# A change to a kernel

A Trainium2 kernel in raw Bass. Each change is traced through the code before it is run; then its result is given, and at the end why.

## The inputs

From the reference program:

~~~python
D_MODEL = 1024
BATCH = 1
SEQ = 2048
DEPTH = 2
GRID_W = 64
CTX_LEN = 256
D_MIX = 1024
FOUR_GROUPS = 4
FOUR_DIM = 64
D_FOUR = FOUR_GROUPS * FOUR_DIM
NA_HEADS = 6
NA_HEAD_DIM = 64
D_NA = NA_HEADS * NA_HEAD_DIM
NA_KH = 8
NA_KW = 16
GLA_HEADS = 4
GLA_DK = 48
GLA_DV = 96
D_GLA_K = GLA_HEADS * GLA_DK
D_GLA_V = GLA_HEADS * GLA_DV
GLA_RANK = 16
GLA_TAU = 16.0
GLA_CHUNK = 64
ROPE_BASE = 10000.0
EPS = 1e-6
IN_SIZES = (D_FOUR, D_FOUR, D_NA, D_NA, D_NA, D_NA, D_GLA_K, D_GLA_K, D_GLA_V, D_GLA_V, GLA_RANK, GLA_RANK)
D_IN = sum(IN_SIZES)
IN_SPLITS = tuple(int(s) for s in np.cumsum(IN_SIZES)[:-1])
_first_inputs = first_inputs
_narrow_inputs = first_inputs
DEPTH_2 = 1
N_HEADS = 8
HEAD_DIM = 64
ATTN_WIDTH = N_HEADS * HEAD_DIM
DILATIONS = ((128, 1), (512, 4), (2048, 16))
BLK = 128
ROPE_THETA = 10000.0
GMLP_GROUPS = 4
GMLP_WIDTH = D_MODEL // 2
GMLP_GROUP_DIM = GMLP_WIDTH // GMLP_GROUPS
CHUNK = 128
IN_COLS = 4 * ATTN_WIDTH + 3 * GMLP_WIDTH
def setup_inputs(seed=0):
    out = dict(first_inputs(seed))
    for name, value in second_inputs(seed + 1).items():
        if name != "x":
            out[name + "_2"] = value
    return out
def setup_inputs(seed=0):
    import zlib
    import numpy as np
    out = dict(_drawn_inputs(seed))
    spreads = {}
    factors = {'ctx': 3.016,
     'q_norm_2': 8.0,
     'k_norm_2': 8.0,
     'ln_v_g_2': 5.587,
     'ln_v_b_2': 6.109,
     'b_spatial_2': 2.918,
     'g_ple_2': 2.861,
     'b_ple_gate_2': 2.991}
    for name, (base, spread) in spreads.items():
        noise = np.random.default_rng([zlib.crc32(name.encode()), seed]).standard_normal(out[name].shape)
        drawn = base * np.exp(spread * noise) if base else spread * noise
        out[name] = __import__('jax').numpy.asarray(drawn.astype(out[name].dtype))
    for name, factor in factors.items():
        out[name] = (out[name] * factor).astype(out[name].dtype)
    return out
~~~

## The kernel

This version passes the check below. Parts that the changes do not touch are left out, as marked.

~~~python
import math
import numpy as np
import concourse.bass as bass
from concourse import mybir
from contextlib import contextmanager
F32 = mybir.dt.float32
F32R = mybir.dt.float32r
I32 = mybir.dt.int32
ALU = mybir.AluOpType
ACT = mybir.ActivationFunctionType
AX = mybir.AxisListType
D = 1024
KC = D // 128
LX, LC = 2048, 256
LT = LX + LC
NT = LT // 128
NX = LX // 128
DEPTH = 2
EPS = 1e-6
D_FOUR, D_NA, D_GK, D_GV = 256, 384, 192, 384
# ... lines 21 to 24 left out
GH, GDK, GDV, RANK, CH = 4, 48, 96, 16, 64
NCH = LT // CH
CM = 12
TM = 1024 + D_NA + D_GV
# ... lines 29 to 35 left out
class Phase:
    def __init__(self, nc, name):
        self.nc, self.name = nc, name
    def sb(self, name, shape, dt=F32):
        return self.nc.alloc_sbuf_tensor(f"{self.name}_{name}", list(shape), dt)
# ... lines 41 to 62 left out
        cs = P.sb("cs", [128, KC, 2])
# ... lines 64 to 115 left out
                    nc.vector.tensor_tensor(keep["scale"][:, :, s], tp[:, 16 + s:32:2], nw[:, :], ALU.mult)
# ... lines 117 to 277 left out
def project_tm(P, nc, hT, w, dst, widths, funcs, tiles, heads=None, spatial=None):
    n_chunks, width = len(funcs), max(widths)
    at = [sum(tiles[:c]) for c in range(n_chunks + 1)]
# ... lines 281 to 385 left out
class Neighbourhood:
    def __init__(self, P, last):
        self.last = last
# ... lines 389 to 394 left out
        self.q_in, self.k_in, self.pad_ok, self.pad_in, self.pad_out, self.t_in, self.z_ok = [P.sem(s) for s in (
            "q_in", "k_in", "pad_ok", "pad_in", "pad_out", "t_in", "tz_ok")]
# ... lines 397 to 414 left out
    def scale(self, nc, pool):
# ... lines 416 to 419 left out
    def bias(self, nc, dve):
# ... lines 421 to 432 left out
def fourier_phase(nc, l, io, keep, na):
    with phase(nc, f"four{l}") as P:
# ... lines 435 to 445 left out
        fx_in, w_in, d1_in, d2_in, w2_mm, w2_ok, ab_mm, ab_dve, ab_act, y_mm, y_ev, o_mm, o_ev = [P.sem(s) for s in (
# ... lines 447 to 450 left out
        o_out = [P.sem(f"o_out{j}") for j in range(3)]
# ... lines 452 to 454 left out
        NO = 16 if na.last else 16 + 2
        with nc.Block() as block:
# ... lines 457 to 475 left out
            def _(pool):
                na.clear(nc, pool)
                na.scale(nc, pool)
                for n in range(NO):
                    pool.wait_ge(o_ev, n + 1)
                    if n < 16:
                        dst = io["mix"][0:LX, 0:256].rearrange("(a b c) d -> b a c d", a=16, b=16)[n, :, :, :]
# ... lines 483 to 557 left out
def neighbourhood_phase(nc, l, io, keep, na):
    with phase(nc, f"na{l}") as P:
# ... lines 560 to 569 left out
        ops, otp = P.ps("ops"), P.ps("otp")
        (v_in, s_mm, m_ok, e_ok, ta_mm, tb_mm, ta_ev, tb_ev, pv_mm, ot_ev, back_mm, pz_ok, o_ev) = [P.sem(s) for s in (
            "v_in", "s_mm", "m_ok", "e_ok", "ta_mm", "tb_mm", "ta_ev", "tb_ev", "pv_mm", "ot_ev", "back_mm", "pz_ok", "o_ev")]
        o_out = [P.sem(f"o_out{j}") for j in range(2)]
        tiles = []
# ... lines 575 to 592 left out
        with nc.Block() as block:
# ... lines 594 to 623 left out
                        last = nc.tensor.transpose(tpa[0:nk, j * 128:(j + 1) * 128], s_sb[n % 3][:, c0:c0 + nk], keep["ident"][:, :])
# ... lines 625 to 629 left out
                            last = nc.tensor.transpose(tpb[0:nk, j * 128:(j + 1) * 128], s_sb[n % 3][:, c0:c0 + nk], keep["ident"][:, :])
# ... lines 631 to 649 left out
                    nc.tensor.transpose(ops[:, c * 128:(c + 1) * 128], ot[p % 2][:, :], keep["ident"][:, :]).then_inc(back_mm, 1)
# ... lines 651 to 667 left out
            def _(dve):
                def softmax_max(n):
# ... lines 670 to 676 left out
                    if inner:
                        nc.vector.tensor_tensor_reduce(out=ss[:, 0:wl + 256], in0=ps[:, 0:wl + 256], in1=ti[:, h, :], scale=-1.0,
                                                       scalar=HIGHEST, op0=ALU.add, op1=ALU.min, accum_out=m[:, 1:2]).then_inc(m_ok, 1)
                        return
                    if nr:
                        bias = t2[:, h, b0:b0 + nr, :].rearrange("p r c -> p (r c)")
                        nc.vector.tensor_tensor_reduce(out=ss[:, 0:wl], in0=ps[:, 0:wl], in1=bias, scale=-1.0, scalar=HIGHEST,
                                                       op0=ALU.add, op1=ALU.min, accum_out=m[:, 0:1])
# ... lines 685 to 696 left out
                def out(i):
                    dve.wait_ge(back_mm, NPT * (i + 1))
                    dve.wait_ge(e_ok, NA_H * (i + 1))
                    if i >= 2:
                        dve.wait_ge(o_out[i % 2], 16 * (i // 2))
                    nc.vector.reciprocal(rd[:, i % 2, :], st[:, i % 2, :, 3])
                    dve.drain()
                    nc.vector.tensor_tensor(o[i % 2][:, :].rearrange("p (h d) -> p h d", d=64),
                                            ops[:, 0:D_NA].rearrange("p (h d) -> p h d", d=64),
                                            rd[:, i % 2, :, None].to_broadcast([128, NA_H, 64]), ALU.mult).then_inc(o_ev, 1)
# ... lines 707 to 719 left out
            def _(act):
                def exps(n):
# ... lines 722 to 727 left out
                    act.activation(s_sb[n % 3][:, 0:w], s_sb[n % 3][:, 0:w], ACT.Exp, scale=-1.0, bias=m[:, 1:2],
                                   accum_out=m[:, 3:4]).then_inc(e_ok, 1)
                def values_out(p):
                    act.wait_ge(pv_mm, p + 1)
                    if p >= 2:
                        act.wait_ge(back_mm, p - 1)
                    act.activation(ot[p % 2][:, :], otp[:, 0:128], ACT.Copy).then_inc(ot_ev, 1)
                exps(0)
                for n in range(NU):
                    if n + 1 < NU:
                        exps(n + 1)
                    if n % 2 and n >= 2:
                        values_out(n // 2 - 1)
                    act.wait_ge(tb_mm, n + 1)
                    if n >= 4:
                        act.wait_ge(pv_mm, n // 2 - 1)
                    ks = key_tiles(units[n][0])
                    last = act.activation(pt[n // 2 % 2][:, n % 2, 4:6, :], tpb[:, 0:256].rearrange("p (a b) -> p a b", b=128), ACT.Copy)
                    if ks[-1][2] == 64:
                        last = act.activation(pt[n // 2 % 2][0:64, n % 2, 6, :], tpb[0:64, 256:384], ACT.Copy)
# ... lines 748 to 966 stand in the diff
                            for d in range(2):
                                c, nx = order[d][s], order[d][s + 1]
                                nc.vector.scalar_tensor_tensor(S[:, d, nx, :], S[:, d, c, :], eb[:, d, c:c + 1],
                                                               ups[c % 2][i % 2][:, (s - steps[0]) * GDV:(s - steps[0] + 1) * GDV],
# ... lines 971 to 1027 stand in the diff
                     io["x"][t * 128:(t + 1) * 128, :] if t < NX else io["ctx"][(t - NX) * 128:(t - NX + 1) * 128, :])
    last_layer = l == DEPTH - 1
    NXB = 5 if last_layer else 3
    with phase(nc, f"out{l}") as P:
        raw = [P.sb(f"raw{k}", [128, D]) for k in range(KC)]
        w = Split(P.sb, "w", [128, KC, D])
        gate = P.sb("gate", [128, 2, D])
        gw = P.sb("gw", [128, GH, GDV])
        mx = [P.sb(f"mx{j}", [128, D]) for j in range(2)]
        gt = [P.sb(f"gt{j}", [128, D]) for j in range(2)]
        x = [P.sb(f"x{j}", [128, D]) for j in range(NXB)]
        mT = [Split(P.sb, f"mT{j}", [128, KC, 128]) for j in range(2)]
        y = P.sb("y", [128, D])
        sq = P.sb("sq", [128, GH, GDV])
        ss = P.sb("ss", [128, 2, 2, GH])
# ... lines 1043 to 1056 left out
        with nc.Block() as block:
            @block.sync
            def _(sp):
                for s in range(2):
                    sp.dma_start(gate[:, s, :], bcast_rows(io["gates"][s, :], D)).then_inc(w_in, 16)
                for h in range(GH):
                    sp.dma_start(gw[:, h, :], io["gla_norm_w"][l:l + 1, :].to_broadcast([128, GDV])).then_inc(w_in, 16)
                if last_layer:
                    sp.dma_start(wrow[:, :], bcast_rows(io["norm_f"], D)).then_inc(wrow_in, 16)
                for t in range(NO):
# ... lines 1067 to 1070 left out
                    sp.dma_start(mx[t % 2][:, :], io["mix"][rows, :]).then_inc(ld[t % 2], 16)
                    sp.dma_start(gt[t % 2][:, :], io["ztm"][rows, 0:D]).then_inc(ld[t % 2], 16)
# ... lines 1073 to 1079 left out
            def _(pool):
                for k in range(1, KC, 2):
                    pool.wait_ge(w_hi, k + 1)
                    nc.gpsimd.tensor_tensor(w.lo[:, k, :], raw[k][:, :], w.hi[:, k, :].bitcast(F32), ALU.subtract).then_inc(w_pool, 1)
                for t in range(NO):
                    pool.wait_ge(x_ok, t + 1)
                    pool.dma_start(io["xres"][t * 128:(t + 1) * 128, :], x[t % NXB][:, :]).then_inc(xo[t % NXB], 16)
                for j in range(NXB):
                    pool.wait_ge(xo[j], 16 * ((NO + NXB - 1 - j) // NXB))
            @block.vector
            def _(dve):
                def mixed(t):
                    j = t % 2
                    g = mx[j][:, 640:1024].rearrange("p (h d) -> p h d", d=GDV)
# ... lines 1094 to 1096 left out
                    nc.vector.tensor_reduce(ss[:, j, 0, :], sq[:, :, :], AX.X, ALU.add).then_inc(ss_ok, 1)
# ... lines 1098 to 1106 left out
                def taken(t):
# ... lines 1108 to 1111 left out
                    for i in range(2):
                        if i:
                            dve.wait_ge(t_act, t + 1)
                        src = tp[j][i][:, :].rearrange("p (a b) -> p a b", b=128)
# ... lines 1116 to 1207 left out
class HeadNormRope:
    def __init__(self, P, nc, io, keep):
        self.nc, self.io, self.keep = nc, io, keep
# ... lines 1211 to 1223 left out
         self.pp_ok) = [P.sem(s) for s in ("cst_in", "red_ok", "sc_ok", "sq_ok", "ss_ok", "sr_ok", "n_ok", "y_dve",
                                           "y_pool", "pp_ok")]
    def load(self, sp):
        io = self.io
        for dst, src in ((self.pos_i[:, :], io["positions"]), (self.inv[:, :], bcast_rows(io["inv_freq"], 32)),
                         (self.wqk[:, 0, :], bcast_rows(io["q_norm"], HD)), (self.wqk[:, 1, :], bcast_rows(io["k_norm"], HD))):
# ... lines 1230 to 1250 left out
        for w, (turn, add) in enumerate(((0.25, math.pi / 2), (0.0, 0.0))):
# ... lines 1252 to 1271 left out
    def act(self, act, u, bank):
# ... lines 1273 to 1277 left out
        act.activation(self.ss[:, j, 1, :], self.ss[:, j, 0, :], ACT.Sqrt, scale=1.0 / HD,
                       bias=self.keep["eps"][:, 0:1]).then_inc(self.sr_ok, 1)
# ... lines 1280 to 1319 left out
        self.nc, self.io, self.keep = nc, io, keep
# ... lines 1321 to 1323 left out
        self.cst_in, self.sd_ok, self.sr_ok, self.v_ok = [P.sem(s) for s in ("ln_in", "sd_ok", "ln_sr", "v_ok")]
# ... lines 1325 to 1350 left out
class FinalWeights:
# ... lines 1352 to 1363 left out
    def load_gate(self, sp, io, k):
        src = io["w_ple_gate"][k * 128:(k + 1) * 128, :] if k < KC else io["w_ple_proj"][(k - KC) * 128:(k - KC + 1) * 128, :]
# ... lines 1366 to 1371 left out
def branch_phase(nc, io, keep, fw):
# ... lines 1373 to 1381 left out
    with phase(nc, "br") as P:
# ... lines 1383 to 1393 left out
        S = [[P.ps(f"S{h}{j}") for j in range(2)] for h in range(2)]
        T = [P.ps(f"T{a}") for a in range(2)]
# ... lines 1396 to 1419 left out
        with nc.Block() as block:
# ... lines 1421 to 1505 left out
                        last = nc.tensor.transpose(O[:, c:c + 128], ot[s % 2][:, a, :], keep["ident"][:, :])
# ... lines 1507 to 1530 left out
            def _(dve):
                def maxima(s):
# ... lines 1533 to 1536 left out
                    c0 = 128 * halves(n)[0]
# ... lines 1538 to 1546 left out
                def take(s, a):
# ... lines 1548 to 1550 left out
                    src = T[a][:, :].rearrange("p (a b) -> p a b", b=128)
# ... lines 1552 to 1567 left out
            def _(act):
                def taken(u):
                    t = u // 2
                    act.wait_ge(x_mm, u + 1)
                    if u % 2:
                        dst, src = kT[:, :, :, 8 * t:8 * t + 8], T[1][:, :].rearrange("p (a m c) -> p a c m", m=8, c=16)
# ... lines 1574 to 1586 left out
                def values_out(s):
                    act.wait_ge(pv_mm, s + 1)
                    if s >= 2:
                        act.wait_ge(back_mm, s - 1)
                    act.activation(ot[s % 2][:, :, :], OT[:, 0:256].rearrange("p (a b) -> p a b", b=128), ACT.Copy).then_inc(ot_ev, 1)
# ... lines 1592 to 1605 left out
def mixed_phase(nc, io, keep, fw):
    with phase(nc, "mo") as P:
# ... lines 1608 to 1620 left out
        TD, TE, SG = P.ps("TD"), P.ps("TE"), P.ps("SG")
        (cst_in, wsT_mm, wsT_ok, ed_ok, ex_ok, sg_mm, sg_ev, mx_ok, t_mm, hi_act, t_ev, o_mm, h_ok, sq_ok) = [P.sem(n) for n in (
            "cst_in", "wsT_mm", "wsT_ok", "ed_ok", "ex_ok", "sg_mm", "sg_ev", "mx_ok", "t_mm", "hi_act", "t_ev", "o_mm", "h_ok", "sq_ok")]
# ... lines 1624 to 1691 left out
                    last = nc.tensor.transpose(TD[:, g * 128:(g + 1) * 128], ws[:, g, :], keep["ident"][:, :])
# ... lines 1693 to 1801 left out
def last_phase(nc, io, keep, fw):
    with phase(nc, "fin") as P:
# ... lines 1804 to 1814 left out
        TD, TE, TP = P.ps("TD"), P.ps("TE"), P.ps("TP")
        hi = lambda k: fw.wo.hi[:, k, :] if k < KC else fw.wo.lo[:, k - KC, :]
        lo = lambda k: fw.wo.lo[:, k + 2, :] if k < KC - 2 else wl[:, k - KC + 2, :]
        (cst_in, rs_ok, r_ok, w_hi, w_dve, w_pool, hn_ok, t_mm, p_mm, hi_act, t_ev, g_mm, pl_mm, gb_ok, sg_ok, out_ok) = [P.sem(n) for n in (
            "cst_in", "rs_ok", "r_ok", "w_hi", "w_dve", "w_pool", "hn_ok", "t_mm", "p_mm", "hi_act", "t_ev", "g_mm", "pl_mm",
            "gb_ok", "sg_ok", "out_ok")]
# ... lines 1821 to 1856 left out
                        last = nc.tensor.transpose(TP[:, k * 128:(k + 1) * 128], pl[t % 2][:, k * 128:(k + 1) * 128], keep["ident"][:, :])
# ... lines 1858 to 1998 left out
    last = l == DEPTH - 1
# ... lines 2000 to 2020 left out
def program(nc, io):
    keep = {
        "ident": nc.alloc_sbuf_tensor("ident", [128, 128], F32),
        "eps": nc.alloc_sbuf_tensor("eps", [128, 1], F32),
        "shift": nc.alloc_sbuf_tensor("shift", [128, KC, 2], F32),
        "scale": nc.alloc_sbuf_tensor("scale", [128, KC, 2], F32),
# ... lines 2027 to 2044 left out
    at = np.cumsum((0,) + sizes)
# ... lines 2046 to 2057 left out
    wa = np.zeros((DEPTH, 64, 256), np.float32)
    wa[:, 0:RANK] = heads_padded(f("w_alpha_fwd"))
    wa[:, 32:32 + RANK] = heads_padded(f("w_alpha_bwd"))
    ba = np.stack([heads_padded(f("b_alpha_fwd")), heads_padded(f("b_alpha_bwd"))], 1)
    ba = ba.reshape(DEPTH, 4, 128).transpose(0, 2, 1)
# ... lines 2063 to 2106 left out
    cs, sn, perm = np.zeros((128, LX)), np.zeros((128, LX)), np.zeros((128, 128))
# ... lines 2108 to 2118 left out
    t["chunk_start"] = np.tile((np.arange(LT) % CH != 0).astype(f4), (128, 1))
    s_, t_ = np.arange(128)[:, None], np.arange(128)[None, :]
    same = (s_ // CH) == (t_ // CH)
# ... lines 2122 to 2132 left out
    io = {n: nc.dram_tensor(f"in_{n}", v.shape, mybir.dt.from_np(v.dtype), kind="ExternalInput").ap()
          for n, v in arrays.items()}
# ... lines 2135 to 2137 left out
        io[n] = nc.dram_tensor(f"scr_{n}", s, F32, kind="ExternalOutput" if n in debug else "Internal").ap()
# ... lines 2139 to 2148 left out
~~~

## The check

Each version is built for the chip and then run in the instruction-level simulator with its race detector on. The run must end, and the outputs must be finite and agree with the reference within bounds. A version can fail by a data race, a semaphore race, a deadlock, NaN or inf, wrong values, a read of memory that it has not written, or a refusal by the build. The simulator fills memory that was never written with NaN and refuses most reads of bytes that still belong to an earlier tile. The race detector takes semaphore waits and drains, with what follows from them, as order. Queue order serves between TensorE's matmuls and transposes, except in the row-tile case below; on another engine it does not order a compute instruction's write after an earlier compute instruction's read, whatever the distance. It also counts as data races, when nothing orders them, two engines on one PSUM bank and 32-partition quadrant, reads included; two matmuls from different row tiles of one tiling mode into one bank and quadrant; and two Pool instructions in which different Q7 cores both read or both write the same 16 partitions, the cores being counted from each operand's start partition. A wait on an engine's compute instruction covers its earlier compute instructions. Most reads of SBUF or PSUM bytes last written under another tensor's name are refused, padding included.

## Change 1, to the kernel above

~~~diff
--- before.py
+++ after.py
@@ -748,219 +748,264 @@
                     last.then_inc(tb_ev, 1)
                 values_out(NP - 1)
 def gla_phase(nc, l, io, keep):
-    NCC = LC // CH
     last_layer = l == DEPTH - 1
     NO = NX if last_layer else NT
     LQ = LX if last_layer else LT
     fwd = list(range(LX // CH, NCH)) + list(range(LX // CH))
     order = [fwd, list(range(NCH - 1, LX // CH - 1, -1)) + list(range(LX // CH - 1, -1, -1))]
     TT = [(i * 512, min(512, LT - i * 512)) for i in range((LT + 511) // 512)]
+    NG = 2 * len(TT)
+    KG = (NT + 3) // 4
     with phase(nc, f"gla{l}") as P:
         perm = P.sb("perm", [128, 128])
         mask = P.sb("mask", [128, 2, 128], I32)
         start = P.sb("start", [128, LT])
+        cs, sn = P.sb("cs", [128, LX]), P.sb("sn", [128, LX])
         wa = P.sb("wa", [64, 256])
         ba = P.sb("ba", [128, 4])
-        z = P.sb("z", [64, LT])
+        ls = P.sb("ls", [128, 1])
+        z = P.sb("z", [128, LT])
         q = P.sb("q", [128, LT])
         k = P.sb("k", [128, LT])
-        v = P.sb("v", [128, NT, 2 * GDV])
-        b = [P.sb(f"b{d}", [128, LT]) for d in range(2)]
-        t1 = [P.sb(f"t{d}", [128, LT]) for d in range(2)]
-        cs, sn = t1[0][:, 0:LX], t1[1][:, 0:LX]
-        qd = [P.sb(f"qd{d}", [128, LT]) for d in range(2)]
-        kd = [P.sb(f"kd{d}", [128, LT]) for d in range(2)]
+        v = P.sb("v", [128, NT, GH * GDV])
+        qd = [[P.sb(f"qd{hh}{d}", [128, LT]) for d in range(2)] for hh in range(2)]
+        kd = [[P.sb(f"kd{hh}{d}", [128, LT]) for d in range(2)] for hh in range(2)]
         kt = [P.sb(f"kt{d}", [128, NT, 128]) for d in range(2)]
+        kt_flat = [kt[d][:, :, :].rearrange("p a b -> p (a b)") for d in range(2)]
+        rot = [[qd[1][0][:, :], qd[1][1][:, :]], kt_flat]
+        ke = [[kd[1][0], kd[1][1]], [z, z]]
         eb = P.sb("eb", [128, 2, NCH])
         S = P.sb("S", [128, 2, NCH, GDV])
         at = P.sb("at", [128, 2, 2, 128])
         asum = [P.sb(f"asum{j}", [128, 2, 128]) for j in range(2)]
         o = [P.sb(f"o{j}", [128, 2 * GDV]) for j in range(2)]
         bank = [P.ps(f"bank{n}") for n in range(8)]
-        turn = lambda d, n: bank[(5 * d + n) % 8]
+        aps = [[bank[2 * j + h] for h in range(2)] for j in range(2)]
         ups = [[bank[2 * p + j] for j in range(2)] for p in range(2)]
-        aps = [[bank[2 * j + h] for h in range(2)] for j in range(2)]
-        ops = [[bank[4 + 2 * j + h] for h in range(2)] for j in range(2)]
+        ops = [bank[4], bank[5]]
+        spare = [list(range(8)), [6, 7]]
+        unit = lambda hh, n: bank[spare[hh][n % len(spare[hh])]]
         UB = 5
         batches = [range(s0, min(s0 + UB, NCH - 1)) for s0 in range(0, NCH - 1, UB)]
         NB = len(batches)
-        names = ("perm_in", "cst_in", "q_in", "k_in", "v_in", "rot_mm", "rot_ev", "qk_ok", "g_mm", "abs_ok", "min_ok", "ln_ok", "b_ok",
-                 "exp_q", "exp_k", "end_ok", "exp_e", "qd_ok", "kd_ok", "kte_ok", "kt_mm", "kt_act", "u_mm", "s_ok",
-                 "a_mm", "a_ok", "o_mm", "o_ok")
+        names = ("perm_in", "dec_in", "rope_in", "cst_in", "q_in", "k_in", "v_in", "rot_mm", "rot_ev", "g_mm", "g_ev", "ln_ok", "b_ok",
+                 "ls_ok", "exp_q", "exp_k", "qd_ok", "kte_ok", "kt_mm", "kt_ev", "u_mm", "s_ok", "a_mm", "a_ok", "o_mm", "o_ok")
         m = {n: P.sem(n) for n in names}
         o_out = [P.sem(f"o_out{j}") for j in range(2)]
-        KG = (NT + 3) // 4
         def group(g):
             return range(4 * g, min(4 * g + 4, NT))
-        def store(sp, g):
-            hh, n = g // NO, g % NO
-            sp.wait_ge(m["o_ok"], g + 1)
-            sp.dma_start(io["mix"][n * 128:(n + 1) * 128, 640 + hh * 192:640 + (hh + 1) * 192],
-                         o[g % 2][:, :]).then_inc(o_out[g % 2], 16)
         with nc.Block() as block:
             @block.sync
             def _(sp):
-                def load_qk(hh):
-                    sp.dma_start(q[:, 0:LQ], io["zcm"][8 + hh, :, 0:LQ]).then_inc(m["q_in"], 16)
-                    sp.dma_start(cs, io["rope_cs"][:, 0, :]).then_inc(m["k_in"], 16)
-                    sp.dma_start(sn, io["rope_cs"][:, 1, :]).then_inc(m["k_in"], 16)
-                    sp.dma_start(k[:, :], io["zcm"][10 + hh, :, :]).then_inc(m["k_in"], 16)
+                for dst, src in ((z[0:RANK, :], io["zcm"][8, GDK:64, :]), (z[32:32 + RANK, :], io["zcm"][8, 64 + GDK:128, :]),
+                                 (wa[:, :], io["w_alpha"][l:l + 1, :, :].rearrange("a p n -> p (a n)")),
+                                 (ba[:, :], io["b_alpha"][l:l + 1, :, :].rearrange("a p n -> p (a n)"))):
+                    sp.dma_start(dst, src).then_inc(m["dec_in"], 16)
                 sp.dma_start(perm[:, :], io["rope_perm"]).then_inc(m["perm_in"], 16)
-                load_qk(0)
-                for dst, src in ((mask[:, :, :], io["gla_mask"]), (start[:, :], io["chunk_start"]),
-                                 (wa[:, :], io["w_alpha"][l:l + 1, :, :].rearrange("a p n -> p (a n)")),
-                                 (ba[:, :], io["b_alpha"][l:l + 1, :, :].rearrange("a p n -> p (a n)")),
-                                 (z[0:RANK, :], io["zcm"][8, GDK:64, :]), (z[32:32 + RANK, :], io["zcm"][8, 64 + GDK:128, :])):
-                    sp.dma_start(dst, src).then_inc(m["cst_in"], 16)
-                for hh in range(2):
-                    if hh:
-                        sp.wait_ge(m["kt_mm"], 2 * KG)
-                        sp.wait_ge(m["kd_ok"], 2)
-                        sp.wait_ge(m["qd_ok"], 2)
-                        load_qk(1)
-                        for n in range(NO):
-                            store(sp, n)
-                    c0 = 1024 + D_NA + hh * 2 * GDV
-                    sp.dma_start(v[:, :, :], io["ztm"][:, c0:c0 + 2 * GDV].rearrange("(t p) c -> p t c", p=128)).then_inc(m["v_in"], 16)
-                for n in range(NO, 2 * NO):
-                    store(sp, n)
+                sp.dma_start(q[:, 0:LQ], io["zcm"][8, :, 0:LQ]).then_inc(m["q_in"], 16)
+                sp.dma_start(sn[:, :], io["rope_cs"][:, 1, :]).then_inc(m["rope_in"], 16)
+                sp.dma_start(cs[:, :], io["rope_cs"][:, 0, :]).then_inc(m["rope_in"], 16)
+                sp.dma_start(k[:, :], io["zcm"][10, :, :]).then_inc(m["k_in"], 16)
+                sp.dma_start(start[:, :], io["chunk_start"]).then_inc(m["cst_in"], 16)
+                sp.dma_start(mask[:, :, :], io["gla_mask"]).then_inc(m["cst_in"], 16)
+                sp.dma_start(v[:, :, :], io["ztm"][:, 1024 + D_NA:TM].rearrange("(t p) c -> p t c", p=128)).then_inc(m["v_in"], 16)
+                sp.wait_ge(m["qd_ok"], 2)
+                sp.dma_start(q[:, 0:LQ], io["zcm"][9, :, 0:LQ]).then_inc(m["q_in"], 16)
+                sp.dma_start(k[:, :], io["zcm"][11, :, :]).then_inc(m["k_in"], 16)
+                for g in range(2 * NO):
+                    hh, n = g // NO, g % NO
+                    sp.wait_ge(m["o_ok"], g + 1)
+                    sp.dma_start(io["mix"][n * 128:(n + 1) * 128, 640 + hh * 192:640 + (hh + 1) * 192],
+                                 o[g % 2][:, :]).then_inc(o_out[g % 2], 16)
                 for j in range(2):
                     sp.wait_ge(o_out[j], 16 * NO)
             @block.tensor
             def _(pe):
-                def products(g):
-                    n = g % NO
-                    if g >= 2:
-                        pe.wait_ge(m["a_ok"], g - 1)
-                    for h in range(2):
-                        for d in range(2):
-                            last = nc.tensor.matmul(aps[g % 2][h][:, d * 128:(d + 1) * 128],
-                                                    kd[d][64 * h:64 * h + 64, n * 128:(n + 1) * 128],
-                                                    qd[d][64 * h:64 * h + 64, n * 128:(n + 1) * 128], start=True, stop=True)
-                    last.then_inc(m["a_mm"], 1)
-                pe.wait_ge(m["perm_in"], 16)
-                for hh in range(2):
-                    pe.wait_ge(m["q_in"], 16 * (hh + 1))
+                def rope(hh, w):
+                    src = k if w else q
+                    pe.wait_ge(m["k_in"] if w else m["q_in"], 16 * (hh + 1))
+                    for n in range(4):
+                        r = 4 * w + n
+                        if hh == 0 or r == 4:
+                            pe.wait_ge(m["g_ev"], NG * (hh + 1))
+                        elif r >= 2:
+                            pe.wait_ge(m["rot_ev"], 8 * hh + r - 1)
+                        nc.tensor.matmul(unit(hh, r)[:, :], perm[:, :], src[:, n * 512:(n + 1) * 512],
+                                         start=True, stop=True).then_inc(m["rot_mm"], 1)
+                def decay(hh, d):
+                    for n, (a, w) in enumerate(TT):
+                        u = len(TT) * d + n
+                        if hh == 1 and u < 2:
+                            pe.wait_ge(m["rot_ev"], 8 + 4)
+                        elif u >= len(spare[hh]):
+                            pe.wait_ge(m["g_ev"], NG * hh + u - len(spare[hh]) + 1)
+                        nc.tensor.matmul(unit(hh, u)[:, 0:w], wa[32 * d:32 * d + RANK, hh * 128:(hh + 1) * 128],
+                                         z[32 * d:32 * d + RANK, a:a + w], start=True, stop=True).then_inc(m["g_mm"], 1)
+                def keys_back(hh, d):
+                    pe.wait_ge(m["kte_ok"], 2 * hh + d + 1)
+                    for g in range(KG):
+                        j = KG * d + g
+                        if j >= len(spare[hh]):
+                            pe.wait_ge(m["kt_ev"], 2 * KG * hh + j - len(spare[hh]) + 1)
+                        else:
+                            pe.wait_ge(m["rot_ev"], 8 * (hh + 1))
+                        for t in group(g):
+                            last = nc.tensor.transpose(unit(hh, j)[:, (t - 4 * g) * 128:(t - 4 * g + 1) * 128],
+                                                       ke[hh][d][:, t * 128:(t + 1) * 128], keep["ident"][:, :])
+                        last.then_inc(m["kt_mm"], 1)
+                def states(hh):
+                    pe.wait_ge(m["kt_ev"], KG * 2 * (hh + 1))
                     if hh:
                         pe.wait_ge(m["a_ok"], NO)
-                        pe.wait_ge(m["o_ok"], NO)
-                    for w, src in enumerate((q, k)):
-                        if w:
-                            pe.wait_ge(m["k_in"], 48 * (hh + 1))
-                        for n in range(4):
-                            last = nc.tensor.matmul(bank[4 * w + n][:, :], perm[:, :], src[:, n * 512:(n + 1) * 512], start=True, stop=True)
-                        last.then_inc(m["rot_mm"], 1)
-                    pe.wait_ge(m["rot_ev"], 2 * hh + 1)
-                    if hh == 0:
-                        pe.wait_ge(m["cst_in"], 16 * 6)
-                    for d in range(2):
-                        for n, (a, w) in enumerate(TT):
-                            if d == 0 and n == 4:
-                                pe.wait_ge(m["rot_ev"], 2 * hh + 2)
-                            if d == 1 and n == 3:
-                                pe.wait_ge(m["abs_ok"], 2 * hh + 1)
-                                pe.wait_ge(m["min_ok"], 2 * hh + 1)
-                            last = nc.tensor.matmul(turn(d, n)[:, 0:w], wa[32 * d:32 * d + RANK, hh * 128:(hh + 1) * 128],
-                                                    z[32 * d:32 * d + RANK, a:a + w], start=True, stop=True)
-                        last.then_inc(m["g_mm"], 1)
-                    pe.wait_ge(m["abs_ok"], 2 * hh + 2)
-                    pe.wait_ge(m["min_ok"], 2 * hh + 2)
-                    for d in range(2):
-                        r = 2 * hh + d
-                        pe.wait_ge(m["kte_ok"], r + 1)
-                        for g in range(KG):
-                            if d == 1 and g == 3:
-                                pe.wait_ge(m["kt_act"], KG * r)
-                            for t in group(g):
-                                last = nc.tensor.transpose(turn(d, g)[:, (t - 4 * g) * 128:(t - 4 * g + 1) * 128],
-                                                           t1[d][:, t * 128:(t + 1) * 128], keep["ident"][:, :])
-                            last.then_inc(m["kt_mm"], 1)
-                    pe.wait_ge(m["kt_act"], KG * 2 * (hh + 1))
-                    pe.wait_ge(m["v_in"], 16 * (hh + 1))
+                    else:
+                        pe.wait_ge(m["v_in"], 16)
                     for i, steps in enumerate(batches):
                         if i >= 2:
                             pe.wait_ge(m["s_ok"], hh * NB + i - 1)
-                        for d in range(2):
-                            for s in steps:
+                        for s in steps:
+                            for d in range(2):
                                 c = order[d][s]
                                 p0 = 64 * (c % 2)
                                 for h in range(2):
                                     last = nc.tensor.matmul(ups[c % 2][i % 2][64 * h:64 * h + 64, (s - steps[0]) * GDV:(s - steps[0] + 1) * GDV],
                                                             kt[d][p0:p0 + 64, c // 2, 64 * h:64 * h + 64],
-                                                            v[p0:p0 + 64, c // 2, h * GDV:(h + 1) * GDV], start=True, stop=True)
+                                                            v[p0:p0 + 64, c // 2, (2 * hh + h) * GDV:(2 * hh + h + 1) * GDV], start=True, stop=True)
                         last.then_inc(m["u_mm"], 1)
                     pe.wait_ge(m["s_ok"], (hh + 1) * NB)
-                    pe.wait_ge(m["qd_ok"], 2 * (hh + 1))
-                    pe.wait_ge(m["kd_ok"], 2 * (hh + 1))
-                    products(hh * NO)
-                    for n in range(NO):
-                        g = hh * NO + n
-                        if n + 1 < NO:
-                            products(g + 1)
-                        pe.wait_ge(m["a_ok"], g + 1)
-                        if g >= 2:
-                            pe.wait_ge(m["o_ok"], g - 1)
+                def products(g):
+                    hh, n = g // NO, g % NO
+                    if g >= 2:
+                        pe.wait_ge(m["a_ok"], g - 1)
+                    for d in range(2):
                         for h in range(2):
-                            oc = ops[g % 2][h][:, 0:GDV]
-                            nc.tensor.matmul(oc, asum[g % 2][:, h, :], v[:, n, h * GDV:(h + 1) * GDV],
-                                             start=True, stop=False, skip_group_check=True)
-                            for cc in range(2):
-                                for d in range(2):
-                                    c = 2 * n + cc
-                                    last = nc.tensor.matmul(ops[g % 2][h][64 * cc:64 * cc + 64, 0:GDV],
-                                                            qd[d][64 * h:64 * h + 64, c * 64:(c + 1) * 64],
-                                                            S[64 * h:64 * h + 64, d, c, :], start=False, stop=(d == 1),
-                                                            skip_group_check=True)
-                        last.then_inc(m["o_mm"], 1)
+                            last = nc.tensor.matmul(aps[g % 2][h][:, d * 128:(d + 1) * 128],
+                                                    kd[hh][d][64 * h:64 * h + 64, n * 128:(n + 1) * 128],
+                                                    qd[hh][d][64 * h:64 * h + 64, n * 128:(n + 1) * 128], start=True, stop=True)
+                    last.then_inc(m["a_mm"], 1)
+                def outputs(g):
+                    hh, n = g // NO, g % NO
+                    pe.wait_ge(m["a_ok"], g + 1)
+                    if g >= 1:
+                        pe.wait_ge(m["o_ok"], g)
+                    for h in range(2):
+                        nc.tensor.matmul(ops[h][:, 0:GDV], asum[g % 2][:, h, :],
+                                         v[:, n, (2 * hh + h) * GDV:(2 * hh + h + 1) * GDV],
+                                         start=True, stop=False, skip_group_check=True)
+                    for d in range(2):
+                        for x in range(2):
+                            for h in range(2):
+                                cc = h ^ x
+                                c = 2 * n + cc
+                                last = nc.tensor.matmul(ops[h][64 * cc:64 * cc + 64, 0:GDV],
+                                                        qd[hh][d][64 * h:64 * h + 64, c * 64:(c + 1) * 64],
+                                                        S[64 * h:64 * h + 64, d, c, :], start=False, stop=(d == 1),
+                                                        skip_group_check=True)
+                    last.then_inc(m["o_mm"], 1)
+                pe.wait_ge(m["dec_in"], 64)
+                decay(0, 0)
+                decay(0, 1)
+                pe.wait_ge(m["perm_in"], 16)
+                rope(0, 0)
+                rope(0, 1)
+                keys_back(0, 0)
+                keys_back(0, 1)
+                states(0)
+                pe.wait_ge(m["qd_ok"], 2)
+                products(0)
+                for n in range(NO):
+                    if n + 1 < NO:
+                        products(n + 1)
+                    if n == 0:
+                        rope(1, 0)
+                    elif n == 1:
+                        decay(1, 0)
+                    elif n == 2:
+                        decay(1, 1)
+                    elif n == 3:
+                        rope(1, 1)
+                    elif n == 12:
+                        keys_back(1, 0)
+                    elif n == 14:
+                        keys_back(1, 1)
+                    outputs(n)
+                states(1)
+                pe.wait_ge(m["qd_ok"], 4)
+                products(NO)
+                for n in range(NO):
+                    if n + 1 < NO:
+                        products(NO + n + 1)
+                    outputs(NO + n)
             @block.vector
             def _(dve):
-                nc.vector.memset(at[:, :, :, :], 0.0)
-                for d in range(2):
-                    nc.vector.memset(S[:, d, order[d][0], :], 0.0)
-                for hh in range(2):
-                    dve.wait_ge(m["q_in"], 16 * (hh + 1))
-                    dve.wait_ge(m["k_in"], 48 * (hh + 1))
-                    for w, x in enumerate((q, k)):
-                        dve.wait_ge(m["rot_mm"], 2 * hh + w + 1)
-                        nc.vector.tensor_tensor(x[:, 0:LX], x[:, 0:LX], cs, ALU.mult)
-                        for n in range(4):
-                            nc.vector.tensor_tensor(b[w][:, n * 512:(n + 1) * 512], bank[4 * w + n][:, :], sn[:, n * 512:(n + 1) * 512], ALU.mult)
-                        dve.drain().then_inc(m["rot_ev"], 1)
-                        nc.vector.tensor_tensor(x[:, 0:LX], x[:, 0:LX], b[w][:, 0:LX], ALU.add)
-                        dve.drain()
-                    nc.vector.tensor_scalar(q[:, 0:LQ], q[:, 0:LQ], GDK ** -0.5, None, ALU.mult).then_inc(m["qk_ok"], 1)
-                    if hh == 0:
-                        dve.wait_ge(m["cst_in"], 16 * 6)
-                    for d in range(2):
-                        r = 2 * hh + d
-                        dve.wait_ge(m["abs_ok"], r + 1)
-                        for n, (a, w) in enumerate(TT):
-                            nc.vector.tensor_scalar(b[d][:, a:a + w], turn(d, n)[:, 0:w], ba[:, 2 * d + hh:2 * d + hh + 1], 0.0, ALU.add, ALU.min)
-                        dve.drain().then_inc(m["min_ok"], 1)
-                    for d in range(2):
-                        r = 2 * hh + d
-                        dve.wait_ge(m["ln_ok"], r + 1)
-                        nc.vector.tensor_tensor(t1[d][:, :], b[d][:, :], t1[d][:, :], ALU.subtract)
-                        dve.drain()
-                        if d == 0:
-                            nc.vector.tensor_tensor_scan(b[d][:, :], start[:, :], t1[d][:, :], 0.0, ALU.mult, ALU.add)
-                        else:
-                            nc.vector.tensor_tensor_scan(b[d][:, ::-1], start[:, :], t1[d][:, ::-1], 0.0, ALU.mult, ALU.add)
-                        dve.drain().then_inc(m["b_ok"], 1)
-                        bc = b[d][:, :].rearrange("p (c t) -> p c t", t=CH)
-                        end = bc[:, :, CH - 1] if d == 0 else bc[:, :, 0]
-                        nc.vector.tensor_tensor(t1[d][:, :].rearrange("p (c t) -> p c t", t=CH),
-                                                end[:, :, None].to_broadcast([128, NCH, CH]), bc, ALU.subtract).then_inc(m["end_ok"], 1)
-                    for d in range(2):
-                        r = 2 * hh + d
-                        dve.wait_ge(m["exp_e"], r + 1)
-                        nc.vector.tensor_tensor(t1[d][:, :], k[:, :], t1[d][:, :], ALU.mult).then_inc(m["kte_ok"], 1)
-                    for d in range(2):
-                        r = 2 * hh + d
-                        dve.wait_ge(m["exp_q"], r + 1)
-                        nc.vector.tensor_tensor(qd[d][:, 0:LQ], q[:, 0:LQ], qd[d][:, 0:LQ], ALU.mult).then_inc(m["qd_ok"], 1)
-                        dve.wait_ge(m["exp_k"], r + 1)
-                        nc.vector.tensor_tensor(kd[d][:, 0:LQ], k[:, 0:LQ], kd[d][:, 0:LQ], ALU.mult).then_inc(m["kd_ok"], 1)
+                def sines(hh, w):
+                    for n in range(4):
+                        r = 4 * w + n
+                        dve.wait_ge(m["rot_mm"], 8 * hh + r + 1)
+                        nc.vector.tensor_tensor(rot[hh][w][:, n * 512:(n + 1) * 512], unit(hh, r)[:, :],
+                                                sn[:, n * 512:(n + 1) * 512], ALU.mult).then_inc(m["rot_ev"], 1)
+                def cosines(hh, x):
+                    nc.vector.tensor_tensor(x[:, 0:LX], x[:, 0:LX], cs[:, :], ALU.mult)
+                    dve.drain()
+                def turned(hh, w, x):
+                    nc.vector.tensor_tensor(x[:, 0:LX], x[:, 0:LX], rot[hh][w][:, 0:LX], ALU.add)
+                    dve.drain()
+                def log_decay(hh, d):
+                    dve.wait_ge(m["ln_ok"], 2 * hh + d + 1)
+                    nc.vector.scalar_tensor_tensor(kd[hh][d][:, :], qd[hh][d][:, :], 0.0, kd[hh][d][:, :], ALU.min, ALU.subtract)
+                    dve.drain()
+                def summed(hh, d):
+                    if d == 0:
+                        nc.vector.tensor_tensor_scan(qd[hh][d][:, :], start[:, :], kd[hh][d][:, :], 0.0, ALU.mult, ALU.add).then_inc(m["b_ok"], 1)
+                    else:
+                        nc.vector.tensor_tensor_scan(qd[hh][d][:, ::-1], start[:, :], kd[hh][d][:, ::-1], 0.0, ALU.mult, ALU.add).then_inc(m["b_ok"], 1)
+                def keys_decayed(hh, d):
+                    dve.wait_ge(m["exp_k"], 2 * hh + d + 1)
+                    nc.vector.tensor_tensor(kd[hh][d][:, :], k[:, :], kd[hh][d][:, :], ALU.mult)
+                    dve.drain()
+                def keys_to_end(hh, d):
+                    if hh and d:
+                        dve.wait_ge(m["kt_mm"], 3 * KG)
+                    nc.vector.tensor_tensor(ke[hh][d][:, :].rearrange("p (c t) -> p c t", t=CH),
+                                            kd[hh][d][:, :].rearrange("p (c t) -> p c t", t=CH),
+                                            eb[:, d, :, None].to_broadcast([128, NCH, CH]), ALU.mult).then_inc(m["kte_ok"], 1)
+                def queries_decayed(hh, d):
+                    dve.wait_ge(m["exp_q"], 2 * hh + d + 1)
+                    nc.vector.tensor_tensor(qd[hh][d][:, 0:LQ], q[:, 0:LQ], qd[hh][d][:, 0:LQ], ALU.mult).then_inc(m["qd_ok"], 1)
+                def prepare(hh, n):
+                    if n == 0:
+                        dve.wait_ge(m["rope_in"], 32)
+                        sines(hh, 0)
+                    elif n == 1:
+                        cosines(hh, q)
+                    elif n == 2:
+                        turned(hh, 0, q)
+                    elif n == 3:
+                        sines(hh, 1)
+                    elif n == 4:
+                        cosines(hh, k)
+                    elif n == 5:
+                        turned(hh, 1, k)
+                    elif n == 6:
+                        log_decay(hh, 0)
+                    elif n == 7:
+                        if hh == 0:
+                            dve.wait_ge(m["cst_in"], 32)
+                        summed(hh, 0)
+                    elif n == 8:
+                        log_decay(hh, 1)
+                    elif n == 9:
+                        summed(hh, 1)
+                    elif n == 10:
+                        keys_decayed(hh, 0)
+                    elif n == 11:
+                        keys_to_end(hh, 0)
+                    elif n == 12:
+                        keys_decayed(hh, 1)
+                    elif n == 13:
+                        keys_to_end(hh, 1)
+                    elif n < 16:
+                        queries_decayed(hh, n - 14)
+                def chain(hh):
                     for i, steps in enumerate(batches):
                         dve.wait_ge(m["u_mm"], hh * NB + i + 1)
                         for s in steps:
@@ -971,57 +1016,100 @@
                                                                ALU.mult, ALU.add)
                             last = dve.drain()
                         last.then_inc(m["s_ok"], 1)
-                    for n in range(NO):
-                        g = hh * NO + n
-                        dve.wait_ge(m["a_mm"], g + 1)
-                        if g >= 2:
-                            dve.wait_ge(m["o_mm"], g - 1)
-                        for h in range(2):
-                            nc.vector.copy_predicated(at[:, h, :, :].rearrange("p a b -> p (a b)"),
-                                                      mask[:, :, :].rearrange("p b c -> p (b c)"), aps[g % 2][h][:, 0:256])
-                        dve.drain()
-                        nc.vector.tensor_tensor(asum[g % 2][:, :, :], at[:, :, 0, :], at[:, :, 1, :], ALU.add).then_inc(m["a_ok"], 1)
-                        dve.drain()
+                def masked(g):
+                    dve.wait_ge(m["a_mm"], g + 1)
+                    if g >= 2:
+                        dve.wait_ge(m["o_mm"], g - 1)
+                    for h in range(2):
+                        nc.vector.copy_predicated(at[:, h, :, :].rearrange("p a b -> p (a b)"),
+                                                  mask[:, :, :].rearrange("p b c -> p (b c)"), aps[g % 2][h][:, 0:256])
+                    dve.drain()
+                    nc.vector.tensor_tensor(asum[g % 2][:, :, :], at[:, :, 0, :], at[:, :, 1, :], ALU.add).then_inc(m["a_ok"], 1)
+                    dve.drain()
+                nc.vector.memset(ls[:, :], math.log(GDK ** -0.5)).then_inc(m["ls_ok"], 1)
+                nc.vector.memset(at[:, :, :, :], 0.0)
+                for d in range(2):
+                    nc.vector.memset(S[:, d, order[d][0], :], 0.0)
+                for n in range(16):
+                    prepare(0, n)
+                chain(0)
+                for n in range(NO):
+                    masked(n)
+                    prepare(1, n)
+                chain(1)
+                for n in range(NO):
+                    masked(NO + n)
             @block.scalar
             def _(act):
-                for hh in range(2):
-                    for d in range(2):
-                        r = 2 * hh + d
-                        act.wait_ge(m["g_mm"], r + 1)
-                        if d == 0:
-                            act.wait_ge(m["qk_ok"], hh + 1)
-                        for n, (a, w) in enumerate(TT):
-                            act.activation(t1[d][:, a:a + w], turn(d, n)[:, 0:w], ACT.Abs, bias=ba[:, 2 * d + hh:2 * d + hh + 1])
-                        act.drain().then_inc(m["abs_ok"], 1)
-                        act.activation(t1[d][:, :], t1[d][:, :], ACT.Exp, scale=-1.0)
-                        act.drain()
-                        act.activation(t1[d][:, :], t1[d][:, :], ACT.Ln, bias=1.0).then_inc(m["ln_ok"], 1)
-                    if hh:
-                        act.wait_ge(m["o_mm"], NO)
-                    for d in range(2):
-                        r = 2 * hh + d
-                        act.wait_ge(m["b_ok"], r + 1)
-                        bc = b[d][:, :].rearrange("p (c t) -> p c t", t=CH)
-                        act.activation(eb[:, d, :], bc[:, :, CH - 1] if d == 0 else bc[:, :, 0], ACT.Exp, scale=1.0 / 16)
-                        act.activation(qd[d][:, 0:LQ], b[d][:, 0:LQ], ACT.Exp, scale=1.0 / 16).then_inc(m["exp_q"], 1)
-                        act.wait_ge(m["end_ok"], r + 1)
-                        act.activation(t1[d][:, :], t1[d][:, :], ACT.Exp, scale=1.0 / 16).then_inc(m["exp_e"], 1)
-                        act.activation(kd[d][:, 0:LQ], b[d][:, 0:LQ], ACT.Exp, scale=-1.0 / 16).then_inc(m["exp_k"], 1)
-                    for d in range(2):
-                        r = 2 * hh + d
-                        for g in range(KG):
-                            act.wait_ge(m["kt_mm"], KG * r + g + 1)
-                            n = len(group(g))
-                            act.activation(kt[d][:, 4 * g:4 * g + n, :],
-                                           turn(d, g)[:, 0:128 * n].rearrange("p (a b) -> p a b", b=128), ACT.Copy).then_inc(m["kt_act"], 1)
-                    for n in range(NO):
-                        g = hh * NO + n
-                        act.wait_ge(m["o_mm"], g + 1)
-                        if g >= 2:
-                            act.wait_ge(o_out[g % 2], 16 * (g // 2))
-                        for h in range(2):
-                            last = act.activation(o[g % 2][:, h * GDV:(h + 1) * GDV], ops[g % 2][h][:, 0:GDV], ACT.Copy)
-                        last.then_inc(m["o_ok"], 1)
+                def gates(hh, d):
+                    for n, (a, w) in enumerate(TT):
+                        u = len(TT) * d + n
+                        act.wait_ge(m["g_mm"], NG * hh + u + 1)
+                        act.activation(qd[hh][d][:, a:a + w], unit(hh, u)[:, 0:w], ACT.Identity,
+                                       bias=ba[:, 2 * d + hh:2 * d + hh + 1]).then_inc(m["g_ev"], 1)
+                    act.drain()
+                def abs_exp(hh, d):
+                    act.activation(kd[hh][d][:, :], qd[hh][d][:, :], ACT.Abs)
+                    act.drain()
+                    act.activation(kd[hh][d][:, :], kd[hh][d][:, :], ACT.Exp, scale=-1.0)
+                    act.drain()
+                def log1p(hh, d):
+                    act.activation(kd[hh][d][:, :], kd[hh][d][:, :], ACT.Ln, bias=1.0).then_inc(m["ln_ok"], 1)
+                def exp_keys(hh, d):
+                    act.wait_ge(m["b_ok"], 2 * hh + d + 1)
+                    bc = qd[hh][d][:, :].rearrange("p (c t) -> p c t", t=CH)
+                    act.activation(eb[:, d, :], bc[:, :, CH - 1] if d == 0 else bc[:, :, 0], ACT.Exp, scale=1.0 / 16)
+                    act.activation(kd[hh][d][:, :], qd[hh][d][:, :], ACT.Exp, scale=-1.0 / 16).then_inc(m["exp_k"], 1)
+                def exp_queries(hh, d):
+                    act.drain()
+                    act.activation(qd[hh][d][:, 0:LQ], qd[hh][d][:, 0:LQ], ACT.Exp, scale=1.0 / 16, bias=ls[:, 0:1]).then_inc(m["exp_q"], 1)
+                def keys_out(hh, d):
+                    for g in range(KG):
+                        j = KG * d + g
+                        act.wait_ge(m["kt_mm"], 2 * KG * hh + j + 1)
+                        n = len(group(g))
+                        act.activation(kt[d][:, 4 * g:4 * g + n, :],
+                                       unit(hh, j)[:, 0:128 * n].rearrange("p (a b) -> p a b", b=128), ACT.Copy).then_inc(m["kt_ev"], 1)
+                def prepare(hh, n):
+                    if n == 1:
+                        gates(hh, 0)
+                    elif n == 2:
+                        gates(hh, 1)
+                    elif n == 3:
+                        abs_exp(hh, 0)
+                    elif n == 4:
+                        abs_exp(hh, 1)
+                    elif n == 5:
+                        log1p(hh, 0)
+                        log1p(hh, 1)
+                    elif n == 8:
+                        exp_keys(hh, 0)
+                    elif n == 9:
+                        exp_queries(hh, 0)
+                    elif n == 10:
+                        exp_keys(hh, 1)
+                    elif n == 11:
+                        exp_queries(hh, 1)
+                    elif n == 12:
+                        keys_out(hh, 0)
+                    elif n == 14:
+                        keys_out(hh, 1)
+                def values_out(g):
+                    act.wait_ge(m["o_mm"], g + 1)
+                    if g >= 2:
+                        act.wait_ge(o_out[g % 2], 16 * (g // 2))
+                    for h in range(2):
+                        last = act.activation(o[g % 2][:, h * GDV:(h + 1) * GDV], ops[h][:, 0:GDV], ACT.Copy)
+                    last.then_inc(m["o_ok"], 1)
+                act.wait_ge(m["ls_ok"], 1)
+                act.wait_ge(m["dec_in"], 64)
+                for n in range(16):
+                    prepare(0, n)
+                for n in range(NO):
+                    prepare(1, n)
+                    values_out(n)
+                for n in range(NO):
+                    values_out(NO + n)
 def out_phase(nc, l, io, keep):
     NO = NX if l == DEPTH - 1 else NT
     xin = lambda t: (io["xres"][t * 128:(t + 1) * 128, :] if l else
~~~

### Trace

1. The diff's hunks, in order.
- Allocations: `cs` and `sn` become own tensors; `ls` is new; `z` grows to 128 partitions; `v` holds all four heads; `qd` and `kd` become 2x2; `b` and `t1` go. Aliases: `rot[0]` = `qd[1][*]`, `rot[1]` = flat `kt`, `ke[0]` = `kd[1][*]`, `ke[1]` = `z` twice.
- PSUM: `aps` and `ups` keep banks 0-3, `ops` is banks 4 and 5, `unit` cycles 8 banks for hh=0 and banks 6,7 for hh=1.
- Semaphores: `dec_in`, `rope_in`, `g_ev`, `ls_ok`, `kt_ev` are new; six or so go.
- SP: new load order; q and k of hh=1 load after `qd_ok` 2.
- PE, DVE, ACT: hh=1 preparation is interleaved with the output loop of hh=0.

2. Space, in bytes per partition. perm 512, mask 1024, start 9216, cs+sn 16384, wa 1024, ba+ls 20, z+q+k 27648, v 18·384·4=27648, qd 36864, kd 36864, kt 18432, eb 288, S 27648, at 2048, asum 2048, o 1536. The sum is 209204. The Trainium skill's SBUF page gives about 208 KiB usable, 212992, leaving 3788. Visible `keep` entries are ident 512, eps 4, shift 64, scale 64. The lines after these entries are left out, so whether `keep` holds more is not shown and the total cannot be closed; the printed part fits with about 3.1 KB over.

3. PSUM, hh=0. `decay(0,*)` runs u=0..9; u=8 waits g_ev 1 and u=9 waits g_ev 2, matching banks 0 and 1. `rope(0,*)` waits g_ev 10 before banks 0-7. `keys_back(0,*)` has j=0..9: j<8 waits rot_ev 8, j=8 waits kt_ev 1. `states(0)` waits kt_ev 10. Every reuse follows its evacuation.

4. PSUM, hh=1, banks 6 and 7. rope r=0,1 write without a wait, but kt_ev 10 was already met in `states(0)`. r=2 waits rot_ev 9, r=3 waits 10. decay u=0,1 wait rot_ev 12; u=2 waits g_ev 11; u=9 waits 18. r=4 waits g_ev 20, which covers both banks; r=5 waits rot_ev 12, r=6 13, r=7 14. `keys_back(1,0)` j=0,1 wait rot_ev 16; j=2 waits kt_ev 11; j=5 waits 14. All correct.

5. Row tiles. In `states` the row tile p0 = 64·(c%2) goes only to bank group `ups[c%2]`, even with d interleaved. In `products` row tile h writes `aps[..][h]`; in `outputs` row tile h writes `ops[h]`. In `decay(1,1)` u=5 shares bank 7 with u=3 from the other row tile, but waits g_ev 14. `ops` is now single: `outputs(g)` waits o_ok g, so ACT has left banks 4 and 5. The full-height start matmul clears the bits and sets them on all columns used; the four later matmuls per head accumulate.

6. Could `rot[0]` in `qd[1]` be overwritten early? ACT `gates(1,0)` waits g_mm 11, which PE issues after `qd_ok` 2, hence after DVE's `turned`. Could `ke[0]` in `kd[1]`? ACT `abs_exp(1,*)` comes after `keys_out(0,*)`, which waited kt_mm 10: PE's reads are over. `rot[1]` in `kt`: DVE writes it after `chain(0)` waited for all u_mm, so PE's reads are over; ACT rewrites it only after kte_ok 3 → kt_mm 11, past both `turned` calls. These are views of one tensor, so the name is unchanged.

7. `z` as `ke[1]`. `keys_to_end(1,0)` writes z after ln_ok 4, which follows g_mm 20, the last decay read. `keys_to_end(1,1)` waits `kt_mm` 3·KG = 15, exactly the end of `keys_back(1,0)`. Before that only rows 0-15 and 32-47 are read, both loaded under dec_in 64; the transposes read z fully written.

8. Same-engine order on DVE. `log_decay` drains before `summed` overwrites qd and reads kd. `keys_decayed` writes kd after `summed` read it with no drain between, but waits exp_k, which follows b_ok. It drains before `keys_to_end`. `masked` drains on both sides of its add.

9. Same-engine order on ACT. `gates` drains, Abs drains, Exp drains, then Ln. `exp_keys` reads qd twice and `exp_queries` overwrites it in place; its first line is `act.drain()`. eb of hh=1 is written after b_ok 3, so after `chain(0)` and the hh=0 `keys_to_end`. ba is covered by dec_in, ls by ls_ok.

10. SP's second load. q's readers are rope(0,0), whose rot_mm DVE waited for, and on DVE `cosines`, `turned` and `queries_decayed`, covered by `qd_ok` 2. k's DVE reads are earlier. cs and sn are never overwritten, with rope_in 32 awaited once.

11. Can the interleave lock? n=0: PE issues products(0), products(1), then rope r=2 needs rot_ev 9; DVE reaches `sines(1,0)` after masked(0), needing a_mm 1. n=1: decay u=2 needs ACT at `gates(1,0)`, after values_out(0), whose o_mm 1 is issued. n=3: rope r=6 needs DVE past masked(3), i.e. a_mm 4 (products(3), issued at n=2) and o_mm 2. ACT n=8 needs b_ok 3 from DVE n=7; ACT 10 needs DVE 9; DVE 12 needs ACT 10. n=12: PE waits kte_ok 3 from DVE n=11; j=2 needs ACT n=12 after values_out(11), o_mm 12 issued. DVE n=13 needs a_mm 14, issued before `keys_back(1,0)`. n=14: kte_ok 4 comes from DVE n=13. No cycle. With NO=16 preparation ends at n=15; with 18, trips 16 and 17 do nothing.

12. Later passes. `states(1)` waits kt_ev 20 and a_ok NO, freeing banks 0-3; S is rewritten after u_mm of hh=1, behind all of `outputs`. asum reuse waits o_mm g-1. o reuse waits o_out 16·(g//2), and SP issues those stores in g order.

13. Values. min(x,0) - ln(1+exp(-|x|)) is the old formula with the bias moved into the Identity. The scale GDK^-0.5 moves into exp as bias ln(GDK^-0.5) and leaves eb untouched. Keys to the end become k·exp(-b/16)·exp(end/16), equal to the old exponent of the difference. exp(-b/16) was already formed for every position in layer 0; overflow needs a mean log decay near -22 over 64 tokens. v columns (2hh+h)·96 match the old offsets. `scalar_tensor_tensor` follows the argument order of the chain's call, and each PSUM-reading DVE operation takes one PSUM input.

14. Weighing. Every reuse, alias and wait count closes on printed lines. The riskiest new access is z written twice as `ke[1]`, closed by `dve.wait_ge(m["kt_mm"], 3 * KG)`. What stays open is whether `keep` has a hidden part, against roughly 3 KB of space. A pass is the forecast.

Verdict before the run: it passes the check (chance of passing: 83 in 100).

### Result

The version passed the check. It also gave the right result on a Trainium2 chip.

## Why change 1 passed

A near version failed with a data race:

~~~text
PsumBankConflict: PSUM bank conflict (core 0): PE WRITE(gla0_bank4) and the earlier PE WRITE(gla0_bank4) both use PSUM bank 4, partitions 64-95, and nothing orders them: the earlier instruction is PE instruction #5408 and engine PE is only synchronized with PE instructions through #5402. PSUM collision: two Tensor Engine matmuls from different row tiles (stationary operands at SBUF partitions 64 and 0, tiling mode 64x64) write the same PSUM bank quadrant (partitions 64-127 and 64-127) without ordering. The PE array runs different row tiles of one tiling mode concurrently; on trn2 this is NRT error 1004 (PSUM_COLLISION) at 4 or more fp32 columns per matmul and silently wrong sums at 1-2 colum [cut]
~~~

From that version to this one:

~~~diff
--- before.py
+++ after.py
@@ -886,8 +886,8 @@
                     hh, n = g // NO, g % NO
                     pe.wait_ge(m["a_ok"], g + 1)
-                    if g >= 2:
-                        pe.wait_ge(m["o_ok"], g - 1)
+                    if g >= 1:
+                        pe.wait_ge(m["o_ok"], g)
                     for h in range(2):
-                        nc.tensor.matmul(ops[g % 2][:, h * GDV:(h + 1) * GDV], asum[g % 2][:, h, :],
+                        nc.tensor.matmul(ops[h][:, 0:GDV], asum[g % 2][:, h, :],
                                          v[:, n, (2 * hh + h) * GDV:(2 * hh + h + 1) * GDV],
                                          start=True, stop=False, skip_group_check=True)
@@ -897,5 +897,5 @@
                                 cc = h ^ x
                                 c = 2 * n + cc
-                                last = nc.tensor.matmul(ops[g % 2][64 * cc:64 * cc + 64, h * GDV:(h + 1) * GDV],
+                                last = nc.tensor.matmul(ops[h][64 * cc:64 * cc + 64, 0:GDV],
                                                         qd[hh][d][64 * h:64 * h + 64, c * 64:(c + 1) * 64],
                                                         S[64 * h:64 * h + 64, d, c, :], start=False, stop=(d == 1),
@@ -1099,5 +1099,7 @@
                     if g >= 2:
                         act.wait_ge(o_out[g % 2], 16 * (g // 2))
-                    act.activation(o[g % 2][:, :], ops[g % 2][:, 0:2 * GDV], ACT.Copy).then_inc(m["o_ok"], 1)
+                    for h in range(2):
+                        last = act.activation(o[g % 2][:, h * GDV:(h + 1) * GDV], ops[h][:, 0:GDV], ACT.Copy)
+                    last.then_inc(m["o_ok"], 1)
                 act.wait_ge(m["ls_ok"], 1)
                 act.wait_ge(m["dec_in"], 64)
~~~

The easiest place to break was `outputs`. For both heads its second-stage matmuls take the stationary operand from `qd[hh][d][64 * h:64 * h + 64, ...]`, so h picks the row tile. Since `cc = h ^ x`, both heads write partitions 64-127 in neighbouring passes: h=1 at x=0, then h=0 at x=1. The near version put both heads in one bank, `ops[g % 2][64 * cc:64 * cc + 64, h * GDV:(h + 1) * GDV]`, split only by columns. Its message names bank 4, partitions 64-127 and stationary partitions 64 and 0. It does not print the d and x of the pair, so the pair is likely one of these neighbours.

The rule stands in the message and on the Trainium skill's PSUM page: two row tiles of one tiling mode may not write one bank and quadrant unordered, and issue order on TensorE does not help. Disjoint columns do not help either.

Here the target is `ops[h][64 * cc:64 * cc + 64, 0:GDV]`, so each bank receives only one row tile from these matmuls. That leaves one buffer per head instead of two alternating ones, so the wait became `pe.wait_ge(m["o_ok"], g)`. `o_ok` is raised on the second of ACT's two copies, which covers both banks. The chip run was right too.

The trace in hindsight. The forecast was right. Step 5 decided it: "row tile h writes `ops[h]`", with the `o_ok` wait for the single buffer. Step 14 named z as the riskiest access, while the near version broke in `ops`.

False details: step 10, "with rope_in 32 awaited once": `dve.wait_ge(m["rope_in"], 32)` stands in `prepare` at n == 0 and runs twice, for hh 0 and 1, harmlessly. Step 1, "six or so go": seven go (`qk_ok`, `abs_ok`, `min_ok`, `end_ok`, `exp_e`, `kd_ok`, `kt_act`). Step 8, "with no drain between": there is one for both d. `log_decay(hh, 1)` drains between `summed(hh, 0)` and `keys_decayed(hh, 0)`, and `keys_decayed(hh, 0)` drains between `summed(hh, 1)` and `keys_decayed(hh, 1)`; the conclusion stands. Step 4 lists j=5 under `keys_back(1,0)`: with KG = 5 that call ends at j=4, and j=5 is the first of `keys_back(1,1)`; its wait of 14 is right.

The space sum recounts to 209204, leaving about 3,600 of about 212,800; the lines left out after the visible `keep` entries kept it open, and the accepted build settles it. The pass also settles the values for the test's inputs, including the overflow doubt in step 13.

To carry over. When a change regroups PSUM outputs of matmuls whose stationary operands start at different partitions, list row tile, bank and quadrant for each write, since separate columns do not separate row tiles. If the banks are then split by row tile instead of by iteration, recheck that the reuse wait has moved from two iterations back to one.
